# A change to a kernel

A Trainium2 kernel in Tile for eight cores. Each change is traced through the code before it is run; then its result is given, and at the end why.

## The inputs

From the reference program:

~~~python
D_MODEL = 1024
BATCH = 1
SEQ = 1024
DEPTH = 1
MIX_WIDTH = D_MODEL
SGU_GROUPS = 4
SGU_CH = D_MODEL // 8
SGU_WIDTH = SGU_GROUPS * SGU_CH
CHUNK = 128
DIFF_HEADS = 4
DIFF_QK_DIM = D_MODEL // 16
DIFF_V_DIM = 2 * DIFF_QK_DIM
DIFF_QK_WIDTH = DIFF_HEADS * 2 * DIFF_QK_DIM
DIFF_WIDTH = DIFF_HEADS * DIFF_V_DIM
Q_BLOCK = 128
IN_WIDTH = 2 * SGU_WIDTH + 2 * DIFF_QK_WIDTH + DIFF_WIDTH
MEM_LEN = 256
MEM_HEADS = 4
MEM_HEAD_DIM = D_MODEL // MEM_HEADS
MEM_WIDTH = MEM_HEADS * MEM_HEAD_DIM
N_GROUPS = 4
EXPERTS_PER_GROUP = 8
N_EXPERTS = N_GROUPS * EXPERTS_PER_GROUP
TOP_K = 2
D_EXPERT = D_MODEL // 2
EXPERT_BLOCK = 128
RMS_EPS = 1e-6
LN_EPS = 1e-5
kernel_name = "hymba_sgu_diffattn_alibi_memxattn_hmoe"
~~~

The reference program's inputs, by name, type and shape, before any split over the cores:

~~~text
x: bfloat16 [1, 1024, 1024]
mem: bfloat16 [1, 256, 1024]
norm_mix: bfloat16 [1, 1024]
w_in: bfloat16 [1, 1024, 2560]
sgu_ln_g: bfloat16 [1, 4, 128]
sgu_ln_b: bfloat16 [1, 4, 128]
sgu_w: bfloat16 [1, 4, 128, 128]
sgu_b: bfloat16 [1, 4, 128]
lambda_q1: bfloat16 [1, 64]
lambda_k1: bfloat16 [1, 64]
lambda_q2: bfloat16 [1, 64]
lambda_k2: bfloat16 [1, 64]
diff_subln: bfloat16 [1, 128]
w_out: bfloat16 [1, 1024, 1024]
norm_xq: bfloat16 [1, 1024]
norm_mem: bfloat16 [1, 1024]
w_q_mem: bfloat16 [1, 1024, 1024]
w_kv_mem: bfloat16 [1, 1024, 2048]
w_o_mem: bfloat16 [1, 1024, 1024]
norm_ffn: bfloat16 [1, 1024]
w_router_group: bfloat16 [1, 1024, 4]
b_router_group: bfloat16 [1, 4]
w_router_expert: bfloat16 [1, 1024, 32]
b_router_expert: bfloat16 [1, 32]
w_gate: bfloat16 [1, 32, 1024, 512]
w_up: bfloat16 [1, 32, 1024, 512]
w_down: bfloat16 [1, 32, 512, 1024]
norm_final: bfloat16 [1024]
~~~

## The kernel

This version passes the check below. Parts that the changes do not touch are left out, as marked.

~~~python
import numpy as np
import concourse.bass as bass
import concourse.tile as tile
from concourse import mybir
from contextlib import ExitStack
F32 = mybir.dt.float32
BF = mybir.dt.bfloat16
F16 = mybir.dt.float16
I32 = mybir.dt.int32
ACT = mybir.ActivationFunctionType
ALU = mybir.AluOpType
AX = mybir.AxisListType
ENG = mybir.EngineType
G8 = [list(range(8))]
C = 24
C0 = 16
C1 = C - C0
A2A = "R p S f -> S p R f"
def input_shard_spec():
    a = ("core_a", "core_b", "hbm")
    return {"x": (None, a, None)}
def kernel(tc, ins, outs):
    with tc.manual_schedule(engines={ENG.PE, ENG.Activation, ENG.DVE, ENG.Pool, ENG.SP}):
        body(tc, ins, outs)
def body(tc, ins, outs):
    nc = tc.nc
    pid_sp = nc.sync.partition_id()
    pid_pl = nc.gpsimd.partition_id()
    with ExitStack() as es:
        cst = es.enter_context(tc.sbuf_pool(name="cst", bufs=1))
        wts = es.enter_context(tc.sbuf_pool(name="wts", bufs=1))
# ... lines 32 to 34 left out
        pA = esA.enter_context(tc.sbuf_pool(name="pA", bufs=1))
        def k4(shape, dt, name):
            return pA.tile(shape, dt, tag="k4", bufs=4, name=name)
        def ps(shape=(128, 512), dt=F32):
            return psp.tile(list(shape), dt, tag="ps", bufs=8, name="pst")
        def small(shape, dt=F32, name="sm"):
            return act.tile(list(shape), dt, name=name)
        def load(dst, src, after=None, **kw):
            d = nc.sync.dma_start(out=dst, in_=src, **kw)
            if after is not None:
                tc.add_manual_dep(d.ins, after.ins.name,
                                  mybir.DependencyInfo(mybir.DependencyClass.Sync, mybir.DependencyReason.DATA), reason="pace")
            return d
        dummy = cst.tile([128, 1], F32, name="dummy")
        def mark():
            return nc.gpsimd.memset(dummy[:], 0.0)
        def bigw(name):
            return wts.tile([128, 8, 1024], BF, tag="bigw", bufs=4, name=name)
        def w8(name, shape):
            return wts.tile(shape, BF, tag="w8", bufs=3, name=name)
        x = pA.tile([128, 1024], BF, name="x")
        load(x[:], ins["x"][0])
        gmx = cst.tile([8, 128], BF, name="gmx")
        load(gmx[:], ins["norm_mix"][0].rearrange("(k p) -> k p", p=128))
        w_in = ins["w_in"][0].rearrange("(k p) n -> p k n", p=128)
        w_qk = bigw("w_qk")
        gl = cst.tile([29, 128], BF, name="gl")
        sgw = wts.tile([128, 4, 128], BF, name="sgw")
        lng = pA.tile([128, 512], BF, name="lng")
        lnb = pA.tile([128, 512], BF, name="lnb")
        lamv = pA.tile([128, 4, 64], BF, name="lamv")
        load(w_qk[:, 0:2], w_in[:, 0:2, 1024:2048])
        load(w_qk[:, 2:4], w_in[:, 2:4, 1024:2048])
        for i, k in enumerate(("norm_mem", "norm_xq", "norm_ffn")):
            load(gl[8 * i:8 * i + 8], ins[k][0].rearrange("(k p) -> k p", p=128))
        load(w_qk[:, 4:6], w_in[:, 4:6, 1024:2048])
        load(w_qk[:, 6:8], w_in[:, 6:8, 1024:2048])
        w_v = w8("w_v", [128, 8, 512])
        load(w_v[:], w_in[:, :, 2048:2560])
        load(gl[24:25], ins["diff_subln"][0:1])
        load(gl[25:29], ins["sgu_b"][0])
        for i, k in enumerate(("lambda_q1", "lambda_k1", "lambda_q2", "lambda_k2")):
            load(lamv[:, i], ins[k][0].partition_broadcast(128))
        w_uv = bigw("w_uv")
        load(w_uv[:, 0:4], w_in[:, 0:4, 0:1024])
        load(w_uv[:, 4:8], w_in[:, 4:8, 0:1024])
        tab = np.zeros((8, 4), np.float32)
        for c in range(8):
            tab[c] = [2.0 ** (-2.0 * (c // 2 + 1)), 1.0 - c % 2, float(c % 2), 0.0]
        tabd = nc.inline_tensor(tab, name="core_table")
        pc = cst.tile([128, 4], F32, name="pc")
        nc.gpsimd.dma_start(out=pc[:], in_=tabd[bass.ds(pid_pl, 1), :].rearrange("a b -> (a b)").partition_broadcast(128))
        idf = cst.tile([128, 128], F32, name="idf")
        nc.gpsimd.memset(idf[:], 1.0)
        nc.gpsimd.affine_select(out=idf[:], in_=idf[:], compare_op=ALU.is_equal, fill=0.0, base=0,
                                pattern=[[-1, 128]], channel_multiplier=1)
        mhalf = cst.tile([128, 4], F32, name="mhalf")
        nc.gpsimd.memset(mhalf[:], -0.5)
        idb = cst.tile([128, 128], BF, name="idb")
        nc.vector.tensor_copy(idb[:], idf[:])
        idh = cst.tile([128, 128], F16, name="idh")
        nc.vector.tensor_copy(idh[:], idf[:])
        def powm(out, in_, eps):
            n = out.free_size() if callable(out.free_size) else out.free_size
            nc.gpsimd.tensor_scalar(out=out, in0=in_, scalar1=eps, scalar2=None, op0=ALU.add)
            nc.gpsimd.tensor_tensor(out=out, in0=out, in1=mhalf[:, 0:n], op=ALU.pow)
        junk = act.tile([128, 1024], BF, name="junk")
        def sq(src, n, ms):
            nc.scalar.activation(junk[:, :src.shape[-1]], src, ACT.Square, scale=float(n) ** -0.5, accum_out=ms)
        def mm(out, pairs, start=True, stop=True, chk=False):
            n = len(pairs)
            for i, (l, r) in enumerate(pairs):
                nc.tensor.matmul(out, l, r, start=(start and i == 0), stop=(stop and i == n - 1), skip_group_check=chk)
        def split(hi, lo, src):
            nc.scalar.copy(hi, src)
            nc.vector.tensor_tensor(out=lo, in0=src, in1=hi, op=ALU.subtract)
        def gsplit(hi, lo, src, g):
            nc.scalar.activation(hi, src, ACT.Copy, scale=g)
            nc.vector.scalar_tensor_tensor(out=lo, in0=src, scalar=g, in1=hi, op0=ALU.mult, op1=ALU.subtract)
        def hilo(name):
            return (act.tile([128, 8, 128], BF, tag="hlh", bufs=2, name=name + "h"),
                    act.tile([128, 8, 128], BF, tag="hll", bufs=2, name=name + "l"))
        def diag(r, name):
            dh = pA.tile([128, 128], BF, tag="dh", bufs=2, name=name + "h")
            dl = pA.tile([128, 128], BF, tag="dl", bufs=2, name=name + "l")
            nc.vector.tensor_scalar(out=dh[:], in0=idf[:], scalar1=r, scalar2=None, op0=ALU.mult)
            nc.vector.scalar_tensor_tensor(out=dl[:], in0=idf[:], scalar=r, in1=dh[:], op0=ALU.mult, op1=ALU.subtract)
            return dh[:], dl[:]
        pg = ps((128, 1024), BF)
        nc.tensor.transpose(pg[:, 0:8], gmx[:], idb[0:8, 0:8])
        gTm = cst.tile([128, 8], F32, name="gTm")
        nc.vector.tensor_copy(gTm[:], pg[:, 0:8])
        ms = small([128, 1], name="msx")
        sq(x[:], 1024, ms[:])
        powm(ms[:], ms[:], 1e-6)
        dg = diag(ms[:], "dgx")
        hT = hilo("hT")
        for q in range(2):
            p = ps()
            for j in range(4):
                k = 4 * q + j
                mm(p[:, 128 * j:128 * j + 128], [(x[:, 128 * k:128 * k + 128], d) for d in dg])
            for j in range(4):
                k = 4 * q + j
                gsplit(hT[0][:, k], hT[1][:, k], p[:, 128 * j:128 * j + 128], gTm[:, k:k + 1])
        ioi = k4([128, 1024], I32, "ioi")
        nc.gpsimd.iota(ioi[:], pattern=[[1, 1024]], base=-896, channel_multiplier=-1)
        bias = pA.tile([128, 1024], F32, name="bias")
        nc.vector.tensor_copy(bias[:], ioi[:])
        nc.vector.tensor_scalar(out=bias[:], in0=bias[:], scalar1=pc[:, 0:1], scalar2=None, op0=ALU.mult)
        nc.gpsimd.affine_select(out=bias[:, 896:1024], in_=bias[:, 896:1024], compare_op=ALU.is_ge, fill=-1e30,
                                base=0, pattern=[[-1, 128]], channel_multiplier=1)
        tri = cst.tile([128, 128], BF, name="tri")
        nc.gpsimd.memset(tri[:], 1.0)
        nc.gpsimd.affine_select(out=tri[:], in_=tri[:], compare_op=ALU.is_gt, fill=0.0, base=0,
                                pattern=[[1, 128]], channel_multiplier=-1)
        ioc_i = cst.tile([128, C], I32, name="ioc_i")
# ... lines 152 to 162 left out
        gT = cst.tile([128, 29], F32, name="gT")
        nc.vector.tensor_copy(gT[:], pg[:, 0:29])
        g_mem, g_xq, g_ffn = gT[:, 0:8], gT[:, 8:16], gT[:, 16:24]
        sgbT = gT[:, 25:29]
        gsub = cst.tile([128, 1], F32, name="gsub")
        nc.vector.tensor_scalar(out=gsub[:], in0=gT[:, 24:25], scalar1=0.8, scalar2=None, op0=ALU.mult)
        qk = [pA.tile([64, 8, 128], BF, tag="qk", bufs=4, name="qk%d" % i) for i in range(4)]
# ... lines 170 to 176 left out
        Q = pA.tile([128, 8, 128], BF, name="Q")
        K = pA.tile([128, 8, 128], BF, name="K")
        KL = pA.tile([64, 8, 128], BF, name="KL")
        V = pA.tile([128, 8, 2, 128], BF, name="V")
        KV = pA.tile([128, 8, 4, 256], BF, name="KV")
        with tc.collective(replica_groups=G8, shared_outs=[Q[:], K[:], KL[:], V[:], KV[:]], sems=3) as cc:
            s_qk, s_v, s_kv = cc.sems
            qh, ql, kh, kl = qk
            for o, i in ((Q[0:64], qh), (K[0:64], kh), (K[64:128], kh), (Q[64:128], ql), (KL[:], kl)):
                cc.remote_dma_broadcast_einops(o, i[:], remote_sem=s_qk, rearrange=A2A)
            cc.wait_inc(s_qk, 80, acquire=[Q[:], K[:], KL[:]])
            m_qk = mark()
            mem = k4([128, 2, 1024], BF, "mem")
            load(mem[:], ins["mem"][0].rearrange("(m p) d -> p m d", p=128), after=m_qk)
            w_kv = wts.tile([128, 8, 256], BF, name="w_kv")
            wkv_d = ins["w_kv_mem"][0].rearrange("(k p) n -> p k n", p=128)
            load(w_kv[:, :, 0:128], wkv_d[:, :, bass.ds(pid_sp * 128, 128)])
            load(w_kv[:, :, 128:256], wkv_d[:, :, bass.ds(pid_sp * 128 + 1024, 128)])
            vd = pA.tile([128, 8, 2, 128], BF, tag="vo", name="vd")
            p = ps()
            mm(p[:], [(hT[i][:, k], w_v[:, k]) for k in range(8) for i in range(2)])
            pv = p[:].rearrange("p (h d) -> p h d", h=4)
            nc.scalar.copy(vd[:, 0::2, 0], pv)
            nc.vector.tensor_tensor(out=vd[:, 0::2, 1], in0=pv, in1=vd[:, 0::2, 0], op=ALU.subtract)
            nc.vector.tensor_copy(vd[:, 1::2], vd[:, 0::2])
            cc.remote_dma_broadcast_einops(V[:].rearrange("p r a d -> p r (a d)"), vd[:].rearrange("p r a d -> p r (a d)"),
                                           remote_sem=s_v, rearrange=A2A)
            cc.wait_inc(s_v, 16, acquire=[V[:]])
            m_v = mark()
            load(sgw[:], ins["sgu_w"][0].rearrange("g t s -> t g s"), after=m_v)
            load(lng[:], ins["sgu_ln_g"][0].rearrange("g c -> (g c)").partition_broadcast(128))
            load(lnb[:], ins["sgu_ln_b"][0].rearrange("g c -> (g c)").partition_broadcast(128))
            w_out = bigw("w_out")
            wo_d = ins["w_out"][0].rearrange("(k p) n -> p k n", p=128)
            load(w_out[:, 0:4], wo_d[:, 0:4])
            load(w_out[:, 4:8], wo_d[:, 4:8])
            gv = pA.tile([128, 4, 128], F32, name="gv")
            uu = pA.tile([128, 512], F32, name="uu")
            pz = ps(), ps()
            for n in range(2):
                mm(pz[n][:], [(hT[i][:, k], w_uv[:, k, 512 - 512 * n:1024 - 512 * n]) for k in range(8) for i in range(2)])
                nc.scalar.activation((gv[:].rearrange("p g c -> p (g c)"), uu[:])[n], pz[n][:], ACT.Gelu)
            osend = [None]
            st = {}
            def S(i):
                nk = (i + 1) * 128
                sb = k4([128, 1024], F32, "sb")
                mxs = small([128, 2], name="mxs%d" % i)
                nch = (nk + 511) // 512
                for c in range(nch):
                    w = min(512, nk - 512 * c)
                    kb = slice(4 * c, 4 * c + w // 128)
                    p = ps()
                    mm(p[:, :w], [(Q[:, i], K[:, kb]), (Q[0:64, i], KL[:, kb])])
                    nc.vector.tensor_tensor_reduce(out=sb[:, 512 * c:512 * c + w], in0=p[:, :w],
                                                   in1=bias[:, 1024 - nk + 512 * c:1024 - nk + 512 * c + w],
                                                   scale=1.0, scalar=-3e38, op0=ALU.add, op1=ALU.max, accum_out=mxs[:, c:c + 1])
                nmx = small([128, 1], name="nmx%d" % i)
                nc.vector.tensor_reduce(out=nmx[:], in_=mxs[:, :nch], axis=AX.X, op=ALU.max, negate=True)
                pr = pA.tile([128, 1024], F16, tag="pr", bufs=3, name="pr")
                sm = small([128, 1], name="smx%d" % i)
                nc.scalar.activation(pr[:, :nk], sb[:, :nk], ACT.Exp, bias=nmx[:], accum_out=sm[:])
                st[i] = [pr, sm]
            def T(i):
                pr, sm = st[i]
                nk = (i + 1) * 128
                pT = ps((128, 1024), F16)
                for b in range(i + 1):
                    nc.tensor.transpose(pT[:, 128 * b:128 * b + 128], pr[:, 128 * b:128 * b + 128], idh[:])
                pts = pA.tile([128, 1024], F16, tag="pts", bufs=2, name="pts")
                h = 128 * ((i + 2) // 2)
                nc.scalar.copy(pts[:, :h], pT[:, :h])
                if h < nk:
                    nc.vector.tensor_copy(pts[:, h:nk], pT[:, h:nk])
                co = small([128, 1], name="co%d" % i)
                nc.vector.reciprocal(co[:], sm[:])
                nc.vector.tensor_tensor(out=co[:], in0=co[:], in1=sgn[:], op=ALU.mult)
                st[i] = [pts, co]
            def P(i):
                pts, co = st[i]
                if i == 7:
                    osend[0] = pA.tile([128, 8, 128], F32, tag="mo", bufs=2, name="osend")
                po = ps((128, 128))
                mm(po[:], [(pts[:, 128 * b:128 * b + 128], V[:, b, a]) for b in range(i + 1) for a in range(2)])
                nc.scalar.activation(osend[0][:, i], po[:], ACT.Copy, scale=co[:])
            lp = small([128, 2, 64], name="lp")
            nc.vector.tensor_tensor(out=lp[:], in0=lamv[:, 0::2], in1=lamv[:, 1::2], op=ALU.mult)
            ld = small([128, 2], name="ld")
            nc.vector.tensor_reduce(out=ld[:], in_=lp[:], axis=AX.X, op=ALU.add)
            le = small([128, 2], name="le")
            nc.scalar.activation(le[:], ld[:], ACT.Exp)
            lam = small([128, 1], name="lam")
            nc.vector.tensor_tensor(out=lam[:], in0=le[:, 0:1], in1=le[:, 1:2], op=ALU.subtract)
            nc.vector.tensor_scalar(out=lam[:], in0=lam[:], scalar1=0.2, scalar2=pc[:, 2:3], op0=ALU.add, op1=ALU.mult)
            sgn = small([128, 1], name="sgn")
            nc.vector.tensor_tensor(out=sgn[:], in0=pc[:, 1:2], in1=lam[:], op=ALU.subtract)
            mm_ = small([128, 2], name="msm")
            mnh = pA.tile([128, 8, 256], BF, tag="mo", bufs=2, name="mnh")
            mnl = pA.tile([128, 8, 256], BF, tag="mo", bufs=2, name="mnl")
            for m in range(2):
                sq(mem[:, m], 1024, mm_[:, m:m + 1])
            powm(mm_[:], mm_[:], 1e-6)
            def mem_norm(lo_k, hi_k, dgs):
                for kk in range(lo_k, hi_k, 2):
                    p = ps()
                    for j in range(2):
                        for m in range(2):
                            k = kk + j
                            mm(p[:, 256 * j + 128 * m:256 * j + 128 * m + 128],
                               [(mem[:, m, 128 * k:128 * k + 128], d) for d in dgs[m]])
                    for j in range(2):
                        k = kk + j
                        gsplit(mnh[:, k], mnl[:, k], p[:, 256 * j:256 * j + 256], g_mem[:, k:k + 1])
            kvs = pA.tile([128, 4, 256], BF, name="kvs")
            def mem_k():
                p = ps()
                mm(p[:, :256], [(w_kv[:, k, 0:128], t[:, k]) for k in range(8) for t in (mnh, mnl)])
                split(kvs[:, 0], kvs[:, 1], p[:, :256])
            def mem_v():
                p = ps()
                for m in range(2):
                    sl = slice(128 * m, 128 * m + 128)
                    mm(p[:, sl], [(t[:, k, sl], w_kv[:, k, 128:256]) for k in range(8) for t in (mnh, mnl)])
                split(kvs[:, 2], kvs[:, 3], p[:, :256])
            wsT = pA.tile([128, 4, 128], BF, name="wsT")
            vnh = pA.tile([128, 512], BF, tag="qk", bufs=4, name="vnh")
            vnl = pA.tile([128, 512], BF, tag="qk", bufs=4, name="vnl")
            ao = uu
            vnf = gv[:].rearrange("p g c -> p (g c)")
            def sgu_w():
                pw = ps((128, 1024), BF)
                for g in range(4):
                    nc.tensor.transpose(pw[:, 128 * g:128 * g + 128], sgw[:, g], idb[:])
                nc.scalar.copy(wsT[:].rearrange("p g t -> p (g t)"), pw[:, :512])
                nc.gpsimd.affine_select(out=wsT[:], in_=wsT[:], compare_op=ALU.is_ge, fill=0.0, base=0,
                                        pattern=[[0, 4], [1, 128]], channel_multiplier=-1)
            mv = small([128, 4, 2], name="mv")
            lr = small([128, 4], name="lr")
            def sgu_stats():
                st6 = small([128, 4, 6], name="st6")
                for g in range(4):
                    nc.vector.bn_stats(out=st6[:, g], in_=gv[:, g])
                    nc.vector.bn_aggr(out=mv[:, g], in_=st6[:, g])
                nc.gpsimd.tensor_copy(lr[:], mv[:, :, 1])
                powm(lr[:], lr[:], 1e-5)
            def sgu_ln():
                for g in range(4):
                    nc.vector.tensor_scalar(out=gv[:, g], in0=gv[:, g], scalar1=mv[:, g, 0:1], scalar2=lr[:, g:g + 1],
                                            op0=ALU.subtract, op1=ALU.mult)
                nc.gpsimd.tensor_tensor(out=vnf, in0=vnf, in1=lng[:], op=ALU.mult)
                nc.gpsimd.tensor_tensor(out=vnf, in0=vnf, in1=lnb[:], op=ALU.add)
            def sgu_mm():
                split(vnh[:], vnl[:], vnf)
                p = ps()
                for g in range(4):
                    sl = slice(128 * g, 128 * g + 128)
                    mm(p[:, sl], [(wsT[:, g], vnh[:, sl]), (wsT[:, g], vnl[:, sl])])
                for g in range(4):
                    sl = slice(128 * g, 128 * g + 128)
                    nc.vector.scalar_tensor_tensor(out=ao[:, sl], in0=p[:, sl], scalar=sgbT[:, g:g + 1], in1=uu[:, sl],
                                                   op0=ALU.add, op1=ALU.mult)
            cT = hilo("cT")
            def a_T():
                p = ps()
                for j in range(4):
                    nc.tensor.transpose(p[:, 128 * j:128 * j + 128], ao[:, 128 * j:128 * j + 128], idf[:])
                split(cT[0][:, 0:4], cT[1][:, 0:4], p[:].rearrange("p (j t) -> p j t", j=4))
            S(7)
            dgm = [diag(mm_[:, m:m + 1], "dgm%d" % m) for m in range(2)]
            mem_norm(0, 4, dgm)
            S(6)
            mem_norm(4, 8, dgm)
            T(7)
            mem_k()
            mem_v()
            P(7)
            cc.remote_dma_broadcast_einops(KV[:].rearrange("p r a d -> p r (a d)"), kvs[:].rearrange("p a d -> p (a d)"),
                                           remote_sem=s_kv, repeat="R p f -> S p R f")
            cc.wait_inc(s_kv, 16, acquire=[KV[:]])
            m_kv = mark()
        S(5)
        T(6)
        sgu_stats()
        S(4)
        P(6)
        T(5)
        sgu_ln()
        S(3)
        sgu_w()
        P(5)
        T(4)
        S(2)
        sgu_mm()
        P(4)
        T(3)
        S(1)
        a_T()
        P(3)
        T(2)
        S(0)
        P(2)
        T(1)
        P(1)
        T(0)
        P(0)
        w_q = bigw("w_q")
        wq_d = ins["w_q_mem"][0].rearrange("(k p) n -> p k n", p=128)
        load(w_q[:, 0:4], wq_d[:, 0:4], after=m_kv)
        load(w_q[:, 4:8], wq_d[:, 4:8])
        orecv = pA.tile([128, 8, 128], F32, tag="vo", name="orecv")
        with tc.collective(replica_groups=G8, shared_outs=[orecv[:]], sems=1) as cc:
            (recv,) = cc.sems
            cc.remote_dma_broadcast_einops(orecv[:], osend[0][:], remote_sem=recv, rearrange=A2A)
            cc.wait_inc(recv, 16, acquire=[orecv[:]])
            m_o = mark()
        w_o = bigw("w_o")
        wom_d = ins["w_o_mem"][0].rearrange("(k p) n -> p k n", p=128)
        load(w_o[:, 0:4], wom_d[:, 0:4], after=m_o)
        load(w_o[:, 4:8], wom_d[:, 4:8])
        brt = cst.tile([128, 36], BF, name="brt")
        load(brt[:, 0:4], ins["b_router_group"][0].partition_broadcast(128))
        load(brt[:, 4:36], ins["b_router_expert"][0].partition_broadcast(128))
        w_r = wts.tile([128, 8, 36], BF, name="w_r")
# ... lines 400 to 404 left out
        WE = {}
        def load_expert(e, after=None):
            wgu = bigw("wgu")
            wd = w8("wd", [128, 4, 1024])
            for t, d in ((wgu[:, :, 0:512], wg_d), (wgu[:, :, 512:1024], wu_d), (wd[:], wd_d)):
                load(t, d[bass.ds(pid_sp * 4 + e, 1)].rearrange("o p k f -> p (o k) f"), after=after)
            WE[e] = (wgu, wd)
# ... lines 412 to 425 left out
        for g in range(4):
            nc.tensor.transpose(p[:, 128 * g:128 * g + 128], oo[:, g], idf[:])
        gsplit(cT[0][:, 4:8], cT[1][:, 4:8], p[:].rearrange("p (j t) -> p j t", j=4), gsub[:])
        def residual(px, lhs, w, ks, res, name, gcols, tT):
            o = act.tile([128, 1024], F32, tag="big", bufs=2, name=name)
            ms2 = small([128, 2], name="ms_" + name)
            for n in range(2):
                sl = slice(512 * n, 512 * n + 512)
                mm(px[n][:], [(lhs[i][:, k], w[:, k, sl]) for k in ks for i in range(2)], start=False)
                nc.vector.tensor_tensor(out=o[:, sl], in0=px[n][:], in1=res[:, sl], op=ALU.add)
            for n in range(2):
                sl = slice(512 * n, 512 * n + 512)
                p = ps()
                for j in range(4):
                    k = 4 * n + j
                    nc.tensor.transpose(p[:, 128 * j:128 * j + 128], o[:, 128 * k:128 * k + 128], idf[:])
                for j in range(4):
                    k = 4 * n + j
                    gsplit(tT[0][:, k], tT[1][:, k], p[:, 128 * j:128 * j + 128], gcols[:, k:k + 1])
                sq(o[:, sl], 1024, ms2[:, n:n + 1])
            r = small([128, 1], name="r_" + name)
            nc.vector.tensor_tensor(out=r[:], in0=ms2[:, 0:1], in1=ms2[:, 1:2], op=ALU.add)
            powm(r[:], r[:], 1e-6)
            return o, r
        xT = hilo("xT")
        x1, r1 = residual(px, cT, w_out, range(4, 8), x, "x1", g_xq, xT)
        load_expert(1)
        rs = small([128, 1], name="rs1")
        nc.vector.tensor_scalar(out=rs[:], in0=r1[:], scalar1=1.0 / 16, scalar2=None, op0=ALU.mult)
        qT = hilo("qT")
        oT = (pA.tile([128, 8, 128], BF, tag="qk", bufs=4, name="oTh"), pA.tile([128, 8, 128], BF, tag="qk", bufs=4, name="oTl"))
        mp = pA.tile([128, 4, 256], F16, tag="qk", bufs=4, name="mp")
        mpT = pA.tile([128, 8, 128], F16, tag="qk", bufs=4, name="mpT")
        px2 = []
        def mA(hd):
            p = ps((128, 256))
            for j in range(2):
                jj = 2 * hd + j
                mm(p[:, 128 * j:128 * j + 128], [(w_q[:, k, 128 * jj:128 * jj + 128], xT[t][:, k]) for k in range(8) for t in range(2)])
            sl = slice(2 * hd, 2 * hd + 2)
            split(qT[0][:, sl], qT[1][:, sl], p[:].rearrange("p (j t) -> p j t", j=2))
# ... lines 467 to 480 left out
        def mC(hd):
            pT = ps((128, 1024), F16)
            for b in range(2):
                nc.tensor.transpose(pT[:, 128 * b:128 * b + 128], mp[:, hd, 128 * b:128 * b + 128], idh[:])
            nc.vector.tensor_copy(mpT[:, 2 * hd:2 * hd + 2].rearrange("p b t -> p (b t)"), pT[:, 0:256])
        def mD(hd):
            p = ps((128, 256))
            for j in range(2):
                R = 2 * hd + j
                mm(p[:, 128 * j:128 * j + 128],
                   [(KV[:, R, 2 + a, 128 * m:128 * m + 128], mpT[:, 2 * hd + m]) for m in range(2) for a in range(2)])
            sl = slice(2 * hd, 2 * hd + 2)
            split(oT[0][:, sl], oT[1][:, sl], p[:].rearrange("p (j t) -> p j t", j=2))
        def mE(hd):
            for n in range(2):
                sl = slice(512 * n, 512 * n + 512)
                mm(px2[n][:], [(oT[i][:, k], w_o[:, k, sl]) for k in (2 * hd, 2 * hd + 1) for i in range(2)],
                   start=(hd == 0), stop=False)
# ... lines 499 to 519 left out
        tT = hilo("tT")
# ... lines 521 to 523 left out
        tb = pC.tile([128, 1024], BF, name="tb")
        gfin = pC.tile([128, 1024], BF, name="gfin")
# ... lines 526 to 532 left out
        gmask = small([128, 4, 1], name="gmask")
        nc.vector.tensor_scalar(out=gmask[:, :, 0], in0=lg[:, 0:4], scalar1=gm[:], scalar2=-1e30, op0=ALU.is_lt, op1=ALU.mult)
        el = small([128, 4, 8], name="el")
        nc.vector.tensor_tensor(out=el[:], in0=lg[:, 4:36].rearrange("p (g e) -> p g e", g=4),
                                in1=gmask[:].broadcast_to([128, 4, 8]), op=ALU.add)
        elf = el[:].rearrange("p g e -> p (g e)")
        m8 = small([128, 8], name="m8")
        nc.vector.max(out=m8[:], in_=elf)
        ab = pC.tile([128, 32], BF, name="ab")
        nc.vector.tensor_scalar(out=ab[:], in0=elf, scalar1=m8[:, 1:2], scalar2=None, op0=ALU.is_ge)
        p = ps((128, 32))
        mm(p[:], [(tri[:], ab[:])])
        slot = small([128, 32], name="slot")
        nc.vector.scalar_tensor_tensor(out=slot[:], in0=p[:], scalar=1.0, in1=ab[:], op0=ALU.add, op1=ALU.mult)
        ioc = cst.tile([128, C], F32, name="ioc")
        nc.gpsimd.tensor_scalar(out=ioc[:], in0=ioc_i[:], scalar1=1.0, scalar2=None, op0=ALU.add)
        D = pC.tile([128, 4, 8, C], BF, name="D")
        slv = slot[:].rearrange("p (s e) -> p e s", e=4)
# ... lines 551 to 553 left out
        xs = pC.tile([128, 4, 8, 8, C], BF, name="xs")
        xr = pC.tile([128, 4, 8, 8, C], BF, name="xr")
        with tc.collective(replica_groups=G8, shared_outs=[xr[:]], sems=4) as cc:
            for e in range(4):
                for dp in range(4):
                    p = ps((128, 2 * 8 * C))
                    for j in range(2):
                        dt = 2 * dp + j
                        mm(p[:, 192 * j:192 * j + 192], [(tb[:, 128 * dt:128 * dt + 128], D[:, e].rearrange("p s c -> p (s c)"))])
                    for j in range(2):
                        dt = 2 * dp + j
                        src = p[:, 192 * j:192 * j + 192].rearrange("p (s c) -> p s c", s=8)
                        if j:
                            nc.scalar.activation(xs[:, e, :, dt], src, ACT.Copy, scale=g_ffn[:, dt:dt + 1])
                        else:
                            nc.vector.tensor_scalar(out=xs[:, e, :, dt], in0=src, scalar1=g_ffn[:, dt:dt + 1], scalar2=None, op0=ALU.mult)
                cc.remote_dma_broadcast_einops(xr[:, e].rearrange("p r k c -> p r (k c)"), xs[:, e].rearrange("p r k c -> p r (k c)"),
                                               remote_sem=cc.sems[e], rearrange=A2A)
                cc.wait_inc(cc.sems[e], 16, acquire=[xr[:, e]])
            m_x = mark()
        load(gfin[:], ins["norm_final"][:].partition_broadcast(128), after=m_x)
        load_expert(3)
        gneg = small([128, 1], name="gneg")
        nc.vector.tensor_scalar(out=gneg[:], in0=gm[:], scalar1=-1.0, scalar2=None, op0=ALU.mult)
        gex = small([128, 4], name="gex")
        gsum = small([128, 1], name="gsum")
# ... lines 580 to 594 left out
        W = small([128, 32], name="W")
# ... lines 596 to 598 left out
        dwc = pC.tile([128, 4, 8, C0], BF, name="dwc")
        dwd = pC.tile([128, 4, 8, C1], BF, name="dwd")
# ... lines 601 to 603 left out
        cm0 = pC.tile([128, 4, 128], BF, name="cm0")
        cm1 = pC.tile([64, 4, 128], BF, name="cm1")
        def combine_mats():
            p0 = ps((128, 1024), BF)
            for e in range(4):
                nc.tensor.transpose(p0[:, 128 * e:128 * e + 128], dwc[:, e].rearrange("p r c -> p (r c)"), idb[:])
            nc.vector.tensor_copy(cm0[:].rearrange("p e t -> p (e t)"), p0[:, :512])
            p1 = ps((128, 1024), BF)
            for e in range(4):
                nc.tensor.transpose(p1[0:64, 128 * e:128 * e + 128], dwd[:, e].rearrange("p r c -> p (r c)"), idb[:])
            nc.vector.tensor_copy(cm1[:].rearrange("p e t -> p (e t)"), p1[0:64, :512])
        y0r = pC.tile([128, 4, 1024], BF, name="y0r")
        y1r = pC.tile([64, 4, 1024], BF, name="y1r")
        HC = {}
        pc_ = []
        def GU(e):
            wgu, wd = WE[e]
            hc = pC.tile([128, 4, 8 * C], BF, tag="hc", bufs=2, name="hc")
            for m2 in range(2):
                pgt, put = ps((128, 2 * 8 * C)), ps((128, 2 * 8 * C))
                for p, o in ((pgt, 0), (put, 512)):
                    for j in range(2):
                        f = o + 128 * (2 * m2 + j)
                        mm(p[:, 192 * j:192 * j + 192], [(wgu[:, k, f:f + 128], xr[:, e, :, k]) for k in range(8)])
                sg = pC.tile([128, 2 * 8 * C], F32, tag="sg", bufs=2, name="sg")
                nc.scalar.activation(sg[:], pgt[:], ACT.Silu)
                sgv = sg[:].rearrange("p (m r c) -> p m r c", m=2, r=8)
                puv = put[:].rearrange("p (m r c) -> p m r c", m=2, r=8)
                for j in range(2):
                    m = 2 * m2 + j
                    for (a, b, lo, n) in ((0, C0, 0, 128), (C0, C, 128, 64)):
                        nc.vector.tensor_tensor(out=hc[:, m, lo:lo + n].rearrange("p (r c) -> p r c", r=8),
                                                in0=puv[:, j, :, a:b], in1=sgv[:, j, :, a:b], op=ALU.mult)
            HC[e] = hc
        def DN(e, cc):
            wgu, wd = WE[e]
            hc = HC[e]
            ys0 = pC.tile([128, 1024], BF, tag="ys0", bufs=2, name="ys0")
            ys1 = pC.tile([64, 1024], BF, tag="ys1", bufs=2, name="ys1")
            for n in range(2):
                sl = slice(512 * n, 512 * n + 512)
                p = ps()
                mm(p[:], [(hc[:, m, 0:128], wd[:, m, sl]) for m in range(4)])
                nc.scalar.copy(ys0[:, sl], p[:])
            cc.remote_dma_broadcast_einops(y0r[:, e], ys0[:], remote_sem=cc.sems[e], rearrange="R (S c) f -> S (R c) f")
            for n in range(2):
                sl = slice(512 * n, 512 * n + 512)
                p = ps()
                mm(p[0:64], [(hc[:, m, 128:192], wd[:, m, sl]) for m in range(4)])
                nc.vector.tensor_copy(ys1[:, sl], p[0:64])
            cc.remote_dma_broadcast_einops(y1r[:, e], ys1[:], remote_sem=cc.sems[e], rearrange="R (S c) f -> S (R c) f")
            cc.wait_inc(cc.sems[e], 32, acquire=[y0r[:, e], y1r[:, e]])
        def CB(e):
            for n in range(2):
                sl = slice(512 * n, 512 * n + 512)
                mm(pc_[n][:], [(cm0[:, e], y0r[:, e, sl])], start=(e == 0), stop=False)
            for n in range(2):
                sl = slice(512 * n, 512 * n + 512)
                mm(pc_[n][:], [(cm1[:, e], y1r[:, e, sl])], start=False, stop=(e == 3))
        with tc.collective(replica_groups=G8, shared_outs=[y0r[:], y1r[:]], sems=4) as cc:
            GU(0)
            GU(1)
            DN(0, cc)
            combine_mats()
            GU(2)
            DN(1, cc)
            GU(3)
            DN(2, cc)
            pc_ += [ps(), ps()]
            CB(0)
            CB(1)
            DN(3, cc)
        CB(2)
        CB(3)
        x3 = act.tile([128, 1024], F32, tag="big", bufs=2, name="x3")
        ms3 = small([128, 2], name="ms3")
        for n in range(2):
            sl = slice(512 * n, 512 * n + 512)
            nc.vector.tensor_tensor(out=x3[:, sl], in0=pc_[n][:], in1=x2[:, sl], op=ALU.add)
            sq(x3[:, sl], 1024, ms3[:, n:n + 1])
        r3 = small([128, 1], name="r3")
        nc.vector.tensor_tensor(out=r3[:], in0=ms3[:, 0:1], in1=ms3[:, 1:2], op=ALU.add)
        powm(r3[:], r3[:], 1e-6)
        fo = pC.tile([128, 1024], BF, name="fo")
        nc.vector.scalar_tensor_tensor(out=fo[:], in0=x3[:], scalar=r3[:], in1=gfin[:], op0=ALU.mult, op1=ALU.mult)
        fa = bigw("fa")
        with tc.collective(replica_groups=G8, shared_outs=[fa[:]], sems=1) as cc:
            (recv,) = cc.sems
            cc.remote_dma_broadcast_einops(fa[:], fo[:], remote_sem=recv, repeat="R p f -> S p R f")
            cc.wait_inc(recv, 16, acquire=[fa[:]])
        nc.sync.dma_start(out=outs[0][0].rearrange("(r p) f -> p r f", p=128), in_=fa[:])
~~~

## The check

Each version is built for the chip and then run in the instruction-level simulator with its race detector on. The run must end, and the outputs must be finite and agree with the reference within bounds. A version can fail by a data race, a semaphore race, a deadlock, NaN or inf, wrong values, a read of memory that it has not written, or a refusal by the build. The simulator fills memory that was never written with NaN and refuses most reads of bytes that still belong to an earlier tile. Tile gives a tile its slot at its first write; tiles of one tag take their slots in the order in which the code first writes them, while other ready work may be reordered; a deadlock over slots is found when the kernel is built.

## Change 1, to the kernel above

~~~diff
--- before.py
+++ after.py
@@ -3,6 +3,7 @@
 import concourse.tile as tile
 from concourse import mybir
 from contextlib import ExitStack
+from concourse.replica_groups import get_cc_xor_peer_info
 F32 = mybir.dt.float32
 BF = mybir.dt.bfloat16
 F16 = mybir.dt.float16
@@ -76,8 +77,12 @@
         for i, k in enumerate(("lambda_q1", "lambda_k1", "lambda_q2", "lambda_k2")):
             load(lamv[:, i], ins[k][0].partition_broadcast(128))
         w_uv = bigw("w_uv")
-        load(w_uv[:, 0:4], w_in[:, 0:4, 0:1024])
-        load(w_uv[:, 4:8], w_in[:, 4:8, 0:1024])
+        mem = k4([128, 2, 1024], BF, "mem")
+        load(mem[:], ins["mem"][0].rearrange("(m p) d -> p m d", p=128))
+        w_kv = wts.tile([128, 8, 256], BF, name="w_kv")
+        wkv_d = ins["w_kv_mem"][0].rearrange("(k p) n -> p k n", p=128)
+        load(w_kv[:, :, 0:128], wkv_d[:, :, bass.ds(pid_sp * 128, 128)])
+        load(w_kv[:, :, 128:256], wkv_d[:, :, bass.ds(pid_sp * 128 + 1024, 128)])
         tab = np.zeros((8, 4), np.float32)
         for c in range(8):
             tab[c] = [2.0 ** (-2.0 * (c // 2 + 1)), 1.0 - c % 2, float(c % 2), 0.0]
@@ -98,6 +103,12 @@
             n = out.free_size() if callable(out.free_size) else out.free_size
             nc.gpsimd.tensor_scalar(out=out, in0=in_, scalar1=eps, scalar2=None, op0=ALU.add)
             nc.gpsimd.tensor_tensor(out=out, in0=out, in1=mhalf[:, 0:n], op=ALU.pow)
+        wz = cst.tile([128, 512], BF, name="wz")
+        nc.gpsimd.memset(wz[:], 0.0)
+        def warm(n, w=128):
+            p = ps()
+            for _ in range(n):
+                nc.tensor.matmul(p[:, :w], wz[:, 0:128], wz[:, :w], start=True, stop=True)
         junk = act.tile([128, 1024], BF, name="junk")
         def sq(src, n, ms):
             nc.scalar.activation(junk[:, :src.shape[-1]], src, ACT.Square, scale=float(n) ** -0.5, accum_out=ms)
@@ -111,6 +122,14 @@
         def gsplit(hi, lo, src, g):
             nc.scalar.activation(hi, src, ACT.Copy, scale=g)
             nc.vector.scalar_tensor_tensor(out=lo, in0=src, scalar=g, in1=hi, op0=ALU.mult, op1=ALU.subtract)
+        def banked(out, make, g):
+            for q in range(2):
+                pp = ps(), ps()
+                for j in range(4):
+                    make(4 * q + j, pp[j % 2][:, 128 * (j // 2):128 * (j // 2) + 128])
+                for j in range(4):
+                    k = 4 * q + j
+                    gsplit(out[0][:, k], out[1][:, k], pp[j % 2][:, 128 * (j // 2):128 * (j // 2) + 128], g[:, k:k + 1])
         def hilo(name):
             return (act.tile([128, 8, 128], BF, tag="hlh", bufs=2, name=name + "h"),
                     act.tile([128, 8, 128], BF, tag="hll", bufs=2, name=name + "l"))
@@ -120,6 +139,7 @@
             nc.vector.tensor_scalar(out=dh[:], in0=idf[:], scalar1=r, scalar2=None, op0=ALU.mult)
             nc.vector.scalar_tensor_tensor(out=dl[:], in0=idf[:], scalar=r, in1=dh[:], op0=ALU.mult, op1=ALU.subtract)
             return dh[:], dl[:]
+        warm(30)
         pg = ps((128, 1024), BF)
         nc.tensor.transpose(pg[:, 0:8], gmx[:], idb[0:8, 0:8])
         gTm = cst.tile([128, 8], F32, name="gTm")
@@ -129,14 +149,7 @@
         powm(ms[:], ms[:], 1e-6)
         dg = diag(ms[:], "dgx")
         hT = hilo("hT")
-        for q in range(2):
-            p = ps()
-            for j in range(4):
-                k = 4 * q + j
-                mm(p[:, 128 * j:128 * j + 128], [(x[:, 128 * k:128 * k + 128], d) for d in dg])
-            for j in range(4):
-                k = 4 * q + j
-                gsplit(hT[0][:, k], hT[1][:, k], p[:, 128 * j:128 * j + 128], gTm[:, k:k + 1])
+        banked(hT, lambda k, p: mm(p, [(x[:, 128 * k:128 * k + 128], d) for d in dg]), gTm)
         ioi = k4([128, 1024], I32, "ioi")
         nc.gpsimd.iota(ioi[:], pattern=[[1, 1024]], base=-896, channel_multiplier=-1)
         bias = pA.tile([128, 1024], F32, name="bias")
@@ -186,12 +199,8 @@
                 cc.remote_dma_broadcast_einops(o, i[:], remote_sem=s_qk, rearrange=A2A)
             cc.wait_inc(s_qk, 80, acquire=[Q[:], K[:], KL[:]])
             m_qk = mark()
-            mem = k4([128, 2, 1024], BF, "mem")
-            load(mem[:], ins["mem"][0].rearrange("(m p) d -> p m d", p=128), after=m_qk)
-            w_kv = wts.tile([128, 8, 256], BF, name="w_kv")
-            wkv_d = ins["w_kv_mem"][0].rearrange("(k p) n -> p k n", p=128)
-            load(w_kv[:, :, 0:128], wkv_d[:, :, bass.ds(pid_sp * 128, 128)])
-            load(w_kv[:, :, 128:256], wkv_d[:, :, bass.ds(pid_sp * 128 + 1024, 128)])
+            load(w_uv[:, 0:4], w_in[:, 0:4, 0:1024], after=m_qk)
+            load(w_uv[:, 4:8], w_in[:, 4:8, 0:1024])
             vd = pA.tile([128, 8, 2, 128], BF, tag="vo", name="vd")
             p = ps()
             mm(p[:], [(hT[i][:, k], w_v[:, k]) for k in range(8) for i in range(2)])
@@ -210,12 +219,18 @@
             wo_d = ins["w_out"][0].rearrange("(k p) n -> p k n", p=128)
             load(w_out[:, 0:4], wo_d[:, 0:4])
             load(w_out[:, 4:8], wo_d[:, 4:8])
+            mm_ = small([128, 2], name="msm")
+            mnh = pA.tile([128, 8, 256], BF, tag="mo", bufs=2, name="mnh")
+            mnl = pA.tile([128, 8, 256], BF, tag="mo", bufs=2, name="mnl")
+            for m in range(2):
+                sq(mem[:, m], 1024, mm_[:, m:m + 1])
+            powm(mm_[:], mm_[:], 1e-6)
             gv = pA.tile([128, 4, 128], F32, name="gv")
             uu = pA.tile([128, 512], F32, name="uu")
-            pz = ps(), ps()
-            for n in range(2):
-                mm(pz[n][:], [(hT[i][:, k], w_uv[:, k, 512 - 512 * n:1024 - 512 * n]) for k in range(8) for i in range(2)])
-                nc.scalar.activation((gv[:].rearrange("p g c -> p (g c)"), uu[:])[n], pz[n][:], ACT.Gelu)
+            def gate(n):
+                p = ps()
+                mm(p[:], [(hT[i][:, k], w_uv[:, k, 512 - 512 * n:1024 - 512 * n]) for k in range(8) for i in range(2)])
+                nc.scalar.activation((gv[:].rearrange("p g c -> p (g c)"), uu[:])[n], p[:], ACT.Gelu)
             osend = [None]
             st = {}
             def S(i):
@@ -244,10 +259,7 @@
                 for b in range(i + 1):
                     nc.tensor.transpose(pT[:, 128 * b:128 * b + 128], pr[:, 128 * b:128 * b + 128], idh[:])
                 pts = pA.tile([128, 1024], F16, tag="pts", bufs=2, name="pts")
-                h = 128 * ((i + 2) // 2)
-                nc.scalar.copy(pts[:, :h], pT[:, :h])
-                if h < nk:
-                    nc.vector.tensor_copy(pts[:, h:nk], pT[:, h:nk])
+                nc.vector.tensor_copy(pts[:, :nk], pT[:, :nk])
                 co = small([128, 1], name="co%d" % i)
                 nc.vector.reciprocal(co[:], sm[:])
                 nc.vector.tensor_tensor(out=co[:], in0=co[:], in1=sgn[:], op=ALU.mult)
@@ -259,34 +271,18 @@
                 po = ps((128, 128))
                 mm(po[:], [(pts[:, 128 * b:128 * b + 128], V[:, b, a]) for b in range(i + 1) for a in range(2)])
                 nc.scalar.activation(osend[0][:, i], po[:], ACT.Copy, scale=co[:])
-            lp = small([128, 2, 64], name="lp")
-            nc.vector.tensor_tensor(out=lp[:], in0=lamv[:, 0::2], in1=lamv[:, 1::2], op=ALU.mult)
-            ld = small([128, 2], name="ld")
-            nc.vector.tensor_reduce(out=ld[:], in_=lp[:], axis=AX.X, op=ALU.add)
-            le = small([128, 2], name="le")
-            nc.scalar.activation(le[:], ld[:], ACT.Exp)
-            lam = small([128, 1], name="lam")
-            nc.vector.tensor_tensor(out=lam[:], in0=le[:, 0:1], in1=le[:, 1:2], op=ALU.subtract)
-            nc.vector.tensor_scalar(out=lam[:], in0=lam[:], scalar1=0.2, scalar2=pc[:, 2:3], op0=ALU.add, op1=ALU.mult)
-            sgn = small([128, 1], name="sgn")
-            nc.vector.tensor_tensor(out=sgn[:], in0=pc[:, 1:2], in1=lam[:], op=ALU.subtract)
-            mm_ = small([128, 2], name="msm")
-            mnh = pA.tile([128, 8, 256], BF, tag="mo", bufs=2, name="mnh")
-            mnl = pA.tile([128, 8, 256], BF, tag="mo", bufs=2, name="mnl")
-            for m in range(2):
-                sq(mem[:, m], 1024, mm_[:, m:m + 1])
-            powm(mm_[:], mm_[:], 1e-6)
-            def mem_norm(lo_k, hi_k, dgs):
-                for kk in range(lo_k, hi_k, 2):
-                    p = ps()
-                    for j in range(2):
+            def mem_norm(dgs):
+                for q in range(2):
+                    pp = ps(), ps()
+                    for j in range(4):
+                        k = 4 * q + j
                         for m in range(2):
-                            k = kk + j
-                            mm(p[:, 256 * j + 128 * m:256 * j + 128 * m + 128],
-                               [(mem[:, m, 128 * k:128 * k + 128], d) for d in dgs[m]])
-                    for j in range(2):
-                        k = kk + j
-                        gsplit(mnh[:, k], mnl[:, k], p[:, 256 * j:256 * j + 256], g_mem[:, k:k + 1])
+                            o = 256 * (j // 2) + 128 * m
+                            mm(pp[j % 2][:, o:o + 128], [(mem[:, m, 128 * k:128 * k + 128], d) for d in dgs[m]])
+                    for j in range(4):
+                        k = 4 * q + j
+                        o = 256 * (j // 2)
+                        gsplit(mnh[:, k], mnl[:, k], pp[j % 2][:, o:o + 256], g_mem[:, k:k + 1])
             kvs = pA.tile([128, 4, 256], BF, name="kvs")
             def mem_k():
                 p = ps()
@@ -341,44 +337,55 @@
                 for j in range(4):
                     nc.tensor.transpose(p[:, 128 * j:128 * j + 128], ao[:, 128 * j:128 * j + 128], idf[:])
                 split(cT[0][:, 0:4], cT[1][:, 0:4], p[:].rearrange("p (j t) -> p j t", j=4))
-            S(7)
-            dgm = [diag(mm_[:, m:m + 1], "dgm%d" % m) for m in range(2)]
-            mem_norm(0, 4, dgm)
-            S(6)
-            mem_norm(4, 8, dgm)
-            T(7)
+            mem_norm([diag(mm_[:, m:m + 1], "dgm%d" % m) for m in range(2)])
             mem_k()
             mem_v()
-            P(7)
             cc.remote_dma_broadcast_einops(KV[:].rearrange("p r a d -> p r (a d)"), kvs[:].rearrange("p a d -> p (a d)"),
                                            remote_sem=s_kv, repeat="R p f -> S p R f")
             cc.wait_inc(s_kv, 16, acquire=[KV[:]])
             m_kv = mark()
+            gate(0)
+            gate(1)
+            lp = small([128, 2, 64], name="lp")
+            nc.vector.tensor_tensor(out=lp[:], in0=lamv[:, 0::2], in1=lamv[:, 1::2], op=ALU.mult)
+            ld = small([128, 2], name="ld")
+            nc.vector.tensor_reduce(out=ld[:], in_=lp[:], axis=AX.X, op=ALU.add)
+            le = small([128, 2], name="le")
+            nc.scalar.activation(le[:], ld[:], ACT.Exp)
+            lam = small([128, 1], name="lam")
+            nc.vector.tensor_tensor(out=lam[:], in0=le[:, 0:1], in1=le[:, 1:2], op=ALU.subtract)
+            nc.vector.tensor_scalar(out=lam[:], in0=lam[:], scalar1=0.2, scalar2=pc[:, 2:3], op0=ALU.add, op1=ALU.mult)
+            sgn = small([128, 1], name="sgn")
+            nc.vector.tensor_tensor(out=sgn[:], in0=pc[:, 1:2], in1=lam[:], op=ALU.subtract)
+            S(7)
+            S(6)
+        sgu_w()
+        sgu_stats()
+        T(7)
         S(5)
+        P(7)
         T(6)
-        sgu_stats()
         S(4)
         P(6)
+        sgu_ln()
         T(5)
-        sgu_ln()
         S(3)
-        sgu_w()
         P(5)
         T(4)
         S(2)
+        P(4)
         sgu_mm()
-        P(4)
         T(3)
         S(1)
-        a_T()
         P(3)
         T(2)
         S(0)
         P(2)
         T(1)
+        T(0)
         P(1)
-        T(0)
         P(0)
+        a_T()
         w_q = bigw("w_q")
         wq_d = ins["w_q_mem"][0].rearrange("(k p) n -> p k n", p=128)
         load(w_q[:, 0:4], wq_d[:, 0:4], after=m_kv)
@@ -433,16 +440,8 @@
                 sl = slice(512 * n, 512 * n + 512)
                 mm(px[n][:], [(lhs[i][:, k], w[:, k, sl]) for k in ks for i in range(2)], start=False)
                 nc.vector.tensor_tensor(out=o[:, sl], in0=px[n][:], in1=res[:, sl], op=ALU.add)
-            for n in range(2):
-                sl = slice(512 * n, 512 * n + 512)
-                p = ps()
-                for j in range(4):
-                    k = 4 * n + j
-                    nc.tensor.transpose(p[:, 128 * j:128 * j + 128], o[:, 128 * k:128 * k + 128], idf[:])
-                for j in range(4):
-                    k = 4 * n + j
-                    gsplit(tT[0][:, k], tT[1][:, k], p[:, 128 * j:128 * j + 128], gcols[:, k:k + 1])
                 sq(o[:, sl], 1024, ms2[:, n:n + 1])
+            banked(tT, lambda k, p: nc.tensor.transpose(p, o[:, 128 * k:128 * k + 128], idf[:]), gcols)
             r = small([128, 1], name="r_" + name)
             nc.vector.tensor_tensor(out=r[:], in0=ms2[:, 0:1], in1=ms2[:, 1:2], op=ALU.add)
             powm(r[:], r[:], 1e-6)
@@ -541,7 +540,9 @@
         ab = pC.tile([128, 32], BF, name="ab")
         nc.vector.tensor_scalar(out=ab[:], in0=elf, scalar1=m8[:, 1:2], scalar2=None, op0=ALU.is_ge)
         p = ps((128, 32))
+        warm(12)
         mm(p[:], [(tri[:], ab[:])])
+        warm(8)
         slot = small([128, 32], name="slot")
         nc.vector.scalar_tensor_tensor(out=slot[:], in0=p[:], scalar=1.0, in1=ab[:], op0=ALU.add, op1=ALU.mult)
         ioc = cst.tile([128, C], F32, name="ioc")
@@ -556,14 +557,14 @@
         with tc.collective(replica_groups=G8, shared_outs=[xr[:]], sems=4) as cc:
             for e in range(4):
                 for dp in range(4):
-                    p = ps((128, 2 * 8 * C))
+                    pp = ps((128, 2 * 8 * C))
                     for j in range(2):
                         dt = 2 * dp + j
-                        mm(p[:, 192 * j:192 * j + 192], [(tb[:, 128 * dt:128 * dt + 128], D[:, e].rearrange("p s c -> p (s c)"))])
+                        mm(pp[:, 192 * j:192 * j + 192], [(tb[:, 128 * dt:128 * dt + 128], D[:, e].rearrange("p s c -> p (s c)"))])
                     for j in range(2):
                         dt = 2 * dp + j
-                        src = p[:, 192 * j:192 * j + 192].rearrange("p (s c) -> p s c", s=8)
-                        if j:
+                        src = pp[:, 192 * j:192 * j + 192].rearrange("p (s c) -> p s c", s=8)
+                        if dp % 2:
                             nc.scalar.activation(xs[:, e, :, dt], src, ACT.Copy, scale=g_ffn[:, dt:dt + 1])
                         else:
                             nc.vector.tensor_scalar(out=xs[:, e, :, dt], in0=src, scalar1=g_ffn[:, dt:dt + 1], scalar2=None, op0=ALU.mult)
@@ -675,6 +676,7 @@
             DN(3, cc)
         CB(2)
         CB(3)
+        fa = bigw("fa")
         x3 = act.tile([128, 1024], F32, tag="big", bufs=2, name="x3")
         ms3 = small([128, 2], name="ms3")
         for n in range(2):
@@ -686,9 +688,19 @@
         powm(r3[:], r3[:], 1e-6)
         fo = pC.tile([128, 1024], BF, name="fo")
         nc.vector.scalar_tensor_tensor(out=fo[:], in0=x3[:], scalar=r3[:], in1=gfin[:], op0=ALU.mult, op1=ALU.mult)
-        fa = bigw("fa")
         with tc.collective(replica_groups=G8, shared_outs=[fa[:]], sems=1) as cc:
             (recv,) = cc.sems
-            cc.remote_dma_broadcast_einops(fa[:], fo[:], remote_sem=recv, repeat="R p f -> S p R f")
-            cc.wait_inc(recv, 16, acquire=[fa[:]])
-        nc.sync.dma_start(out=outs[0][0].rearrange("(r p) f -> p r f", p=128), in_=fa[:])
+            for arm in tc.SwitchCoreId([ENG.Pool], n=256):
+                rank = arm.logical % 8
+                if rank:
+                    to = get_cc_xor_peer_info(arm.logical, rank, node_id_4=arm.node_id_4)
+                    cc.remote_dma(fa[:, rank], fo[:], remote_sem=recv, pid=to.peer_pid, routing_id=to.peer_routing_id,
+                                  dma_engine_mask=to.peer_dma_mask)
+                else:
+                    total = sum(bin(get_cc_xor_peer_info(arm.logical + r, r, node_id_4=arm.node_id_4).peer_dma_mask).count("1")
+                                for r in range(1, 8))
+                    cc.wait_entry_barrier(synchronizes=[fo[:]])
+                    cc.wait_inc(recv, total, acquire=[fa[:]])
+        o = outs[0][0].rearrange("(r p) f -> p r f", p=128)
+        nc.sync.dma_start(out=o[:, 0], in_=fo[:])
+        nc.sync.dma_start(out=o[:, 1:8], in_=fa[:, 1:8])
~~~

### Trace

1. Hunks in order.
 - Import of `get_cc_xor_peer_info`.
 - `mem` (tag `k4`) and `w_kv` loads move to the head; the `w_uv` loads move behind `m_qk`.
 - New `wz` (cst, 1 KiB) and `warm`, which takes a `ps` bank per call.
 - New `banked`, two `ps` banks per half; used for `hT` and in `residual`.
 - `mm_`, `mnh`, `mnl` and their statistics move up; `pz` becomes `gate(n)`; `T` copies `pts` on VectorE alone.
 - `mem_norm` uses two banks per half; the lambda code moves below the KV send; the S/T/P order changes.
 - `warm(12)` and `warm(8)` stand around the slot matmul; the dispatch's `p` becomes `pp`, with the evacuating engine chosen by `dp % 2`.
 - `fa = bigw("fa")` moves up; the final broadcast becomes arms of `SwitchCoreId`; the output store is split in two.

2. Early loads. `mem` is written before `ioi`, so it takes the first `k4` slot and `ioi` the second. With the printed tiles, `sb` of S(7) and S(6) take the third and fourth, and S(5) needs the slot of `ioi` or `mem`. `mem`'s last reader is `mem_norm`, earlier in code than S(5). `[128, 2, 1024]` BF is 4096 bytes per partition, as is `[128, 1024]` F32. `pid_sp` exists from the top of `body`. This closes for the printed lines; lines 152 to 162 and 170 to 176 are left out.

3. `w_uv`. Does the delay change the `bigw` order? First writes remain `w_qk`, `w_uv`, `w_out`, `w_q`: the load after `m_qk` precedes the load of `w_out`. Does the SP queue wait on something behind itself? `m_qk` needs the qk exchange, fed by `w_qk`, which is loaded earlier. `w_v`, needed by `vd`, is also loaded earlier. No cycle.

4. `warm`. `wz` is set by `nc.gpsimd.memset(wz[:], 0.0)` before `warm(30)`, in SBUF, where GpSimd may write. Operands are 128x128 BF and the output is 128 fp32 columns of one bank. Every matmul has `start=True`, and nobody reads the result. In the routing code, `p = ps((128, 32))` is called before `warm(12)`, but the slot comes at first write, so the warm tile simply takes its bank first. `warm` has its own local `p`, so the later `in0=p[:]` still names the slot matmul's tile. That closes.

5. `banked`. For q=0: j=0 and j=2 write columns 0:128 and 128:256 of `pp[0]`; j=1 and j=3 do so in `pp[1]`. The reads use the same `j % 2` and `j // 2`. For q=1, k runs 4 to 7 in two fresh banks. Does `start=True` for j=2 harm j=0 in the same bank? The Trainium skill's PSUM page says `first_mm` clears bits over the bank, not data, and group j=0 has both its matmuls done by then; a cleared bit on a finished group harms nothing. For transposes nothing accumulates. Could ScalarE on j=2 collide with VectorE on j=0 in `pp[0]`? Tile serialises two engines on one bank of one tensor. In `residual`, `px` is read by the add before `banked` begins, and four short-lived banks fit the eight.

6. `mem_norm`. j=0 and j=2 use offsets 0 and 256 of `pp[0]`, with m adding 128, so columns 0:512 are filled exactly. The gsplit of 256 columns at `o` covers both m. Each pair's accumulation ends before the next begins. `mm_` is written by `sq` and `powm` ahead of `diag(mm_...)`; `g_mem` exists before. `mnh` and `mnl` hold both `mo` slots; `osend` is first written in P(7), after `mem_k` and `mem_v` have read them. Closed.

7. Attention order: S7, S6, T7, S5, P7, T6, S4, P6, T5, S3, and at the end P2, T1, T0, P1, P0. `pr` has 3 slots: S4 needs the slot of S7, freed by T7. `pts` has 2: T5 needs T7's, freed by P7; T0 needs T2's, freed by P2, which stands earlier. At most two `pts` are live. `sgn` is written before S(7), hence before T(7) uses it. `nc.vector.tensor_copy(pts[:, :nk], pT[:, :nk])` covers all nk columns: 1024 for i=7, 128 for i=0. `sgu_stats` reads `gv` after `gate(0)`; `sgu_ln`, `sgu_mm` and `a_T` follow in that order, with `uu` from `gate(1)`. `cT` takes the second `hlh` slot after `hT` finishes in `gate`. Pool order: V wait, `powm(mm_)`, KV send, KV wait; every core sends before it waits.

8. Dispatch. With `dp % 2` both j go to one engine; all eight `dt` of `xs` are still written (dp 0 and 2 on VectorE, 1 and 3 on ScalarE). `192 * 2` is 384 fp32, inside a bank. Whether a left-out line reads `p` afterwards cannot be seen; no printed line does.

9. Final exchange. For the core of logical id 3: `rank = 3`, and `get_cc_xor_peer_info(3, 3)` names the peer 3 xor 3 = 0. It sends `fo` to `fa[:, 3]` of core 0. For id 7: 7 xor 7 = 0, into `fa[:, 7]`. For id 0: `rank = 0`, so it sends nothing and waits for `total`, the bit counts of the masks of senders 1 to 7, each computed with the sender's own id and rank, as the sender does. On core 0 the count matches seven sends, and `acquire=[fa[:]]` orders its reads. Core 0 has `fo` for row 0 and `fa[:, 1:8]` for the rest: correct there.

10. Who writes `fa[:, 1:8]` on core 3? Before, `repeat="R p f -> S p R f"` delivered every core's `fo` to every core, and each waited. Now every destination is xor of id and rank, which is always core 0 of the group. So on cores 1 to 7 no remote write arrives, and their arm holds neither a `wait_inc` nor an acquire. Does something else fill `fa` there? `fa` is a fresh `bigw` tile, the slot last held an earlier weight tile, and no memset or copy into `fa` is printed.

11. Is the read on those cores guarded? `nc.sync.dma_start(out=o[:, 1:8], in_=fa[:, 1:8])` stands outside the switch and runs on every core. On core 3 it reads 7 rows of 1024 BF per partition that `fa` never received; the bytes are leftovers of the slot's earlier tile, or unwritten if the slot was cleared at handover. Likewise `o[:, 0]` on core 3 stores core 3's `fo` in rows 0 to 127, which belong to core 0. So even a tolerated read leaves a wrong output on seven cores. Only a check limited to core 0's output, in a simulator that also let the read through, would hide it; no printed line says so.

12. Weighing. Buffers, banks and slots of the first hunks close. The finding is the final gather: on cores 1 to 7 the store reads `fa[:, 1:8]` with no writer, on every schedule, and the simulator refuses bytes of an earlier tile. That comes before any comparison of wrong values. The forecast is a refused read of `fa`; the remaining doubt is whether those seven cores' stores count.

Verdict before the run: it reads memory that it has not written, or goes out of bounds (chance of passing: 35 in 100).

### Result

The version read memory that it had not written, or went out of bounds.

~~~text
concourse.bass_interp.WorkerFailure: Worker process crashed during simulation: 2 (exit code 1), 3 (exit code 1), 4 (exit code 1), 6 (exit code 1), 8 (exit code 1)
Worker 2 raised RuntimeError: Attempt to read data for sbuf tensor fa_2100 (id: 223) accessed memory that's potentially conflicting with
- wgu_973 (line 53, id: 134)
(The other workers' errors are in this exception's `raised`, and on stderr.)
~~~

## Trying a fix

Steps 9 to 11 found it: the message's `fa_2100`, read on worker 2 over the old bytes of `wgu_973`, is the store's unwritten `fa[:, 1:8]`. Each core must receive all eight rows, so the repair broadcasts `fo` again; storing on core 0 alone leaves seven outputs unwritten.

~~~diff
--- before.py
+++ after.py
@@ -691,16 +691,5 @@
         with tc.collective(replica_groups=G8, shared_outs=[fa[:]], sems=1) as cc:
             (recv,) = cc.sems
-            for arm in tc.SwitchCoreId([ENG.Pool], n=256):
-                rank = arm.logical % 8
-                if rank:
-                    to = get_cc_xor_peer_info(arm.logical, rank, node_id_4=arm.node_id_4)
-                    cc.remote_dma(fa[:, rank], fo[:], remote_sem=recv, pid=to.peer_pid, routing_id=to.peer_routing_id,
-                                  dma_engine_mask=to.peer_dma_mask)
-                else:
-                    total = sum(bin(get_cc_xor_peer_info(arm.logical + r, r, node_id_4=arm.node_id_4).peer_dma_mask).count("1")
-                                for r in range(1, 8))
-                    cc.wait_entry_barrier(synchronizes=[fo[:]])
-                    cc.wait_inc(recv, total, acquire=[fa[:]])
-        o = outs[0][0].rearrange("(r p) f -> p r f", p=128)
-        nc.sync.dma_start(out=o[:, 0], in_=fo[:])
-        nc.sync.dma_start(out=o[:, 1:8], in_=fa[:, 1:8])
+            cc.remote_dma_broadcast_einops(fa[:], fo[:], remote_sem=recv, repeat="R p f -> S p R f")
+            cc.wait_inc(recv, 16, acquire=[fa[:]])
+        nc.sync.dma_start(out=outs[0][0].rearrange("(r p) f -> p r f", p=128), in_=fa[:])
~~~

Every core now gets its eight rows of `fa`, each sender adds 2, and the store waits for the 16 through `acquire=[fa[:]]`. The earlier `bigw("fa")` call moves no slot, since the first write decides. The other hunks stay, and the failing read came at their end, so they ran that far on the named cores. What remains is a wrong value in the reordered attention or `banked` code that the crash hid. Chance of passing: 87 in 100.

The patched version passed the check.

The pass confirms that delivery to every core removes the refused read. The patch cures the fault, shown in the simulator and not run on a chip. It gives up the last hunk's one-core gather and split store and leaves the import unused. "Each core must receive all eight rows" holds for the restored store; the page does not say whose outputs are compared. The reordered attention and `banked` passed together, not each alone.

## Why change 1 failed

The deciding rule is the check's: the simulator refuses most reads of bytes that still belong to an earlier tile, here the store's, and a remote write fills the buffer only on the core it is sent to; the count announced in core 0's arm brings no data to cores 1 to 7. Before the change the broadcast pushed every sender's `fo` into all eight cores' `fa`, and each core's store waited for its own count of 16.

On a chip the read is of allocated SBUF and would put old weights into those seven outputs; core 0's result does not depend on them, so likely only the checker objects (not run).

The trace in hindsight. The forecast was right. Steps 10 and 11 decided it, and of step 11's two cases the message shows the earlier tile's bytes. Step 3's "`m_qk` needs the qk exchange" is false: `cc.wait_inc` executes nothing by default and `mark()` only writes `dummy`, so the mark does not wait for arrival; its no-cycle result stands. Step 7's "V wait" and "KV wait" in the Pool order are false for the same reason. Step 9's "waits for `total`" is loose in the same way: core 0's arm only declares the count, and the store of `fa` after the join is what waits for it. Step 9 rested on a guess about the helper's xor, which the failure fits. The patched version fills every core's `fa`, so its pass leaves open step 11's doubt about a check limited to core 0.

To carry over. When an all-to-all broadcast is replaced by sends to one core, check every read after the switch on the cores that receive nothing: the destination tile there needs a writer, with the right data if those cores' results are wanted, or the read can move into the receiving arm if only that core's result is wanted.
